# A change to a kernel

A Trainium2 kernel in raw Bass. Each change is traced through the code before it is run; then its result is given, and at the end why.

## The inputs

From the reference program:

~~~python
D_MODEL = 1024
BATCH = 1
SEQ = 2048
DEPTH = 1
CHUNK = 64
N_META = 16
HEAD_DIM = 64
N_Q_HEADS = 16
N_KV_HEADS = 2
Q_PER_KV = N_Q_HEADS // N_KV_HEADS
ATTN_WIDTH = N_Q_HEADS * HEAD_DIM
KV_WIDTH = N_KV_HEADS * HEAD_DIM
WINDOW = 128
WINDOW_CHUNKS = WINDOW // CHUNK
ROT_DIM = HEAD_DIM // 4
ROPE_THETA = 500000.0
POOL_WINDOWS = (2, 4, 8, 16)
N_POOL_GROUPS = len(POOL_WINDOWS)
POOL_WIDTH = D_MODEL
POOL_GROUP_DIM = POOL_WIDTH // N_POOL_GROUPS
MIX_WIDTH = ATTN_WIDTH + POOL_WIDTH
SPLIT_SIZES = (ATTN_WIDTH, KV_WIDTH, KV_WIDTH, ATTN_WIDTH, POOL_WIDTH, POOL_WIDTH)
IN_WIDTH = sum(SPLIT_SIZES)
SPLIT_POINTS = tuple(int(s) for s in np.cumsum(SPLIT_SIZES)[:-1])
EPS = 1e-6
NEG_INF = -1e30
kernel_name = "hymba_swa_sink_pool_hybrid"
_drawn_inputs = setup_inputs
def setup_inputs(seed: int = 0) -> dict:
    key = jax.random.key(seed)
    ks = jax.random.split(key, 9)
    f32 = jnp.float32
    x = jax.random.normal(ks[0], (BATCH, SEQ, D_MODEL), f32)
    meta_tokens = jax.random.normal(ks[1], (N_META, D_MODEL), f32)
    norm_gain = 1.0 + 0.02 * jax.random.normal(ks[2], (DEPTH, D_MODEL), f32)
    w_in = jax.random.normal(ks[3], (DEPTH, D_MODEL, IN_WIDTH), f32) * (D_MODEL ** -0.5)
    attn_sinks = jax.random.normal(ks[4], (DEPTH, N_Q_HEADS), f32)
    w_pool = jax.random.normal(ks[5], (DEPTH, N_POOL_GROUPS, POOL_GROUP_DIM, POOL_GROUP_DIM), f32) * (POOL_GROUP_DIM ** -0.5)
    pool_scale = 1.0 + 0.1 * jax.random.normal(ks[6], (DEPTH, POOL_WIDTH), f32)
    w_out = jax.random.normal(ks[7], (DEPTH, MIX_WIDTH, D_MODEL), f32) * (MIX_WIDTH ** -0.5)
    final_norm_gain = 1.0 + 0.02 * jax.random.normal(ks[8], (D_MODEL,), f32)
    return {"x": x, "meta_tokens": meta_tokens, "norm_gain": norm_gain, "w_in": w_in,
            "attn_sinks": attn_sinks, "w_pool": w_pool, "pool_scale": pool_scale,
            "w_out": w_out, "final_norm_gain": final_norm_gain}
def setup_inputs(seed=0):
    import zlib
    import numpy as np
    out = dict(_drawn_inputs(seed))
    spreads = {}
    factors = {'meta_tokens': 2.77, 'norm_gain': 5.472, 'attn_sinks': 8.0, 'final_norm_gain': 2.996}
    for name, (base, spread) in spreads.items():
        noise = np.random.default_rng([zlib.crc32(name.encode()), seed]).standard_normal(out[name].shape)
        drawn = base * np.exp(spread * noise) if base else spread * noise
        out[name] = jnp.asarray(drawn.astype(out[name].dtype))
    for name, factor in factors.items():
        out[name] = (out[name] * factor).astype(out[name].dtype)
    return out
~~~

## The kernel

This version passes the check below. Parts that the changes do not touch are left out, as marked.

~~~python
from contextlib import ExitStack
import numpy as np
import concourse.bass as bass
from concourse import mybir
F32 = mybir.dt.float32
F32R = mybir.dt.float32r
ACT = mybir.ActivationFunctionType
ALU = mybir.AluOpType
AXX = mybir.AxisListType.X
P = 128
D = 1024
KT = D // P
SEQ = 2048
META = 16
CH = 64
HD = 64
HALVES = 2
TOK = SEQ // HALVES
NTT = TOK // P
NCH = TOK // CH
TB = 512
NTB = TOK // TB
HT = 8
PT = 8
NG = 4
KEYS = META + 2 * CH
KPITCH = KEYS + META
META0 = 2 * CH
EPS = 1e-6
SOFTMAX_STEPS = 3
WARM = 20
# ... lines 32 to 38 stand in the diff
TPG = NTT // TG
# ... lines 40 to 47 stand in the diff
        arena = ctx.enter_context(nc.sbuf_tensor("arena", [P, (229344 - base - 64) // 4], F32))
        cursor = [base]
        def at(offset, name, shape, dt=F32):
            return nc.alloc_sbuf_tensor_at(name, shape, dt, offset=offset)
        def place(name, shape, dt=F32):
            size = 4 * int(np.prod(shape[1:]))
            offset = cursor[0]
            cursor[0] += (size + 31) // 32 * 32
            return at(offset, name, shape, dt), offset
        zh, zh_at = place("zh", [P, NTT, KT, P], F32R)
        zl, zl_at = place("zl", [P, NTT, KT, P], F32R)
        rows_in = [at(offset + 4 * TPG * D, name, [P, TPG, D]) for name, offset in (("rows0", zh_at), ("rows1", zl_at))]
# ... lines 60 to 72 stand in the diff
        swapped = at(pool_at + 12288, "swapped", [P, TOK])
        junk = at(pool_at + 12288, "junk", [P, D])
        r_at = cursor[0]
        pth, pth_at = place("pth", [P, 2, TB], F32R)
        ptl, _ = place("ptl", [P, 2, TB], F32R)
        probs = at(pth_at, "probs", [P, 4, 2 * KEYS])
        ptm, _ = place("ptm", [P, TB], F32R)
        qh, _ = place("qh", [P, HT * CH], F32R)
        ql, _ = place("ql", [P, HT * CH], F32R)
        kmask, _ = place("kmask", [P, 2, CH])
        km, _ = place("km", [P, META])
        kms, _ = place("kms", [P, META])
        kmm, _ = place("kmm", [P, 2, META])
        vm, _ = place("vm", [P, META])
        vmm, _ = place("vmm", [P, 2 * META])
        mprod, _ = place("mprod", [P, 2 * P])
        assert cursor[0] <= r_at + 4 * 4096
        xr = at(r_at, "xr", [P, 4, D])
        cursor[0] = r_at + 4 * 4096
        ubuf, u_at = place("ubuf", [P, PRE + TOK])
        rotsrc = at(u_at, "rotsrc", [P, TOK])
# ... lines 94 to 101 stand in the diff
        vl, _ = place("vl", [P, 4, HD], F32R)
        vmeta, _ = place("vmeta", [P, P], F32R)
        ident, _ = place("ident", [P, P])
        halo, _ = place("halo", [P, PT, META])
        zm, _ = place("zm", [P, KT, 2, META], F32R)
        cst, _ = place("cst", [P, 32])
        rotm, _ = place("rotm", [P, 2, META])
        stat, _ = place("stat", [P, 72])
        small, _ = place("small", [P, 16])
        assert cursor[0] <= 229344, cursor[0]
        sinks, pscale = cst[:, 10:18], cst[:, 18:26]
        wh, wl = wsplit[:, :, 0, :], wsplit[:, :, 1, :]
# ... lines 114 to 119 left out
        ps = ctx.enter_context(nc.psum_tensor("ps", [P, 8, TB], F32))
        OB, SPARE, PB = 4, 5, (6, 7)
        def sem(name):
            return ctx.enter_context(nc.semaphore(name))
# ... lines 124 to 128 left out
        rot_tab = sem("rot_tab")
# ... lines 130 to 136 left out
        z_ssq, z_std, z_rstd, z_norm, z_t, z_hi, z_lo = (sem("z_" + n) for n in ("ssq", "std", "rstd", "norm", "t", "hi", "lo"))
        w_hi, w_lo, c_used = sem("w_hi"), sem("w_lo"), sem("c_used")
        pb_done = [sem(f"pb_done{i}") for i in range(2)]
        pb_free = [sem(f"pb_free{i}") for i in range(2)]
        rot_in, rot_sw, rot_sin, rot_cos, rot_done = (sem("rot_" + n) for n in ("in", "sw", "sin", "cos", "done"))
        v_in, v_t, v_tok = sem("v_in"), sem("v_t"), sem("v_tok")
        vmm_r, vm_t, vm_hi, vm_done = sem("vmm_r"), sem("vm_t"), sem("vm_hi"), sem("vm_done")
        m_prod, m_sb, m_done, m_ev = sem("m_prod"), sem("m_sb"), sem("m_done"), sem("m_ev")
        km_sw, km_chain, km_done = sem("km_sw"), sem("km_chain"), sem("km_done")
        tanh_r = sem("tanh_r")
        s_done, s_mask, s_max, s_negm, s_sarg, s_exp = (sem("s_" + n) for n in ("done", "mask", "max", "negm", "sarg", "exp"))
        d_sum, d_rcp, p_ready, t_done = sem("d_sum"), sem("d_rcp"), sem("p_ready"), sem("t_done")
        pt_hi, pt_lo = sem("pt_hi"), sem("pt_lo")
# ... lines 150 to 162 stand in the diff
            return BLOCKS * h + A_TILES + GROUP_BLOCKS * g + r
        def block_c(h, tg, e):
            return BLOCKS * h + A_TILES + B_BLOCKS + C_STEPS * tg + e
        def use_a(h, a):
            return USES * h + a
        def use_b(h, g, r):
            return USES * h + A_TILES + GROUP_BLOCKS * g + r
        LAST_BLOCK = BLOCKS * HALVES - 1
# ... lines 171 to 178 stand in the diff
            elif not isinstance(pos, int) or pos > 2:
                eng.wait_ge(pb_done[1], USES * h + pos - 1)
            elif h > 0:
                slot_free_c(eng, h - 1, TG, pos)
        def slot_free_c(eng, h, tg, e):
            if not isinstance(e, int) or e >= 2:
                eng.wait_ge(c_used, (TG * h + tg) * (C_STEPS - 1) + e - 1)
            elif tg == 0:
                eng.wait_ge(pb_done[1], USES * (h + 1) + e - 1)
            elif e == 0:
# ... lines 189 to 197 stand in the diff
            def load(b, slot, src, size=1024, slot_first=False):
# ... lines 199 to 209 stand in the diff
                if h > 0:
                    for a in range(2):
                        load(block_a(h, a), a, wa[a])
# ... lines 213 to 223 stand in the diff
                            load(block_c(h, tg, 2 * i + slot), slot, wo[2 * i + slot])
            for t in range(TPG):
                sp.wait_ge(f_out, NTT * (HALVES - 1) + TPG + t + 1)
                sp.dma_start(out[HALVES - 1, TPG + t], rows[1][:, t, :]).then_inc(out_last, 16)
            sp.wait_ge(out_last, 16 * TPG)
        @block.gpsimd
        def _(pool):
            gp = nc.gpsimd
# ... lines 232 to 236 left out
            gp.memset(kl[:, :, :].bitcast(F32), 0.0).then_inc(s_done, CREDIT)
            gp.memset(vh[:, :, :].bitcast(F32), 0.0).then_inc(o_gate, CREDIT)
            gp.memset(vl[:, :, :].bitcast(F32), 0.0).then_inc(o_done, CREDIT)
            def load_tables(h):
                gp.dma_start(cos_t[:, :], rot[h, 0]).then_inc(rot_tab, 16)
                gp.dma_start(sin_t[:, :], rot[h, 1]).then_inc(rot_tab, 16)
            def store_rows(h, tg):
# ... lines 244 to 249 stand in the diff
                    gp.dma_start(xr[:, t - 4, :], x[h, t]).then_inc(x_in[t - 4], 16)
                if h == 0:
# ... lines 252 to 260 left out
                if h == 0:
# ... lines 262 to 277 left out
                    for kv in range(2):
                        last = gp.tensor_tensor(vmm[:, META * kv:META * kv + META], vm[:, :], cst[:, kv:kv + 1].to_broadcast([P, META]), ALU.mult)
# ... lines 280 to 286 left out
                with pool.Fori(0, NCH // 2) as pair:
                    for slot in range(2):
# ... lines 289 to 298 left out
                        gp.tensor_copy(kh[:, :, keys], kmask[:, :, :]).then_inc(ks_hi, 1)
                        settle(pool)
                        pool.wait_ge(qs_hi, n + 1)
                        gp.tensor_tensor(ql[:, :].rearrange("p (j t) -> p j t", t=CH), qk[:, c, 1:1 + HT, :],
                                         qh[:, :].bitcast(F32).rearrange("p (j t) -> p j t", t=CH), ALU.subtract).then_inc(qs_lo, 1)
# ... lines 304 to 310 stand in the diff
                pool.wait_ge(pb_done[1], USES * (h + 1))
                pool.wait_ge(o_done, NCH * (h + 1) + CREDIT)
                gp.dma_start(gainf[:, :], gain_f).then_inc(gf_in, 16)
                if h + 1 < HALVES:
                    gp.dma_start(gainn[:, :], gain_n).then_inc(gn_in, 16)
                    load_tables(h + 1)
                for tg in range(TG):
                    for t in range(TPG):
                        pool.wait_ge(c_used, (TG * h + tg) * (C_STEPS - 1) + 3 * t + 1)
                        gp.dma_start(rows_in[tg][:, t, :], x[h, TPG * tg + t]).then_inc(res_in, 16)
                        if tg == 0 and h + 1 < HALVES:
                            pool.wait_ge(c_used, (TG * h + tg) * (C_STEPS - 1) + 3 * t + 2)
                            gp.dma_start(xr[:, t, :], x[h + 1, t]).then_inc(x_in[t], 16)
# ... lines 324 to 331 left out
        def _(act):
            sc = nc.scalar
            def split_hi(h, pos, slot, size=1024):
                if isinstance(pos, tuple):
                    b = block_c(h, *pos)
                    slot_free_c(act, h, *pos)
                else:
                    b = BLOCKS * h + pos
                    slot_free(act, h, pos)
                act.wait_ge(w_in[slot], 8 * (b - slot + 2))
                sc.activation(wh[:, slot, 0:size], wraw[:, slot, 0:size], ACT.Copy).then_inc(w_hi, 1)
            def square(src, junk, acc):
                return sc.activation(junk, src, ACT.Square, scale=1.0 / 32.0, accum_out=acc)
            def z_head(h, t):
                if h == 0 and t < 4:
                    act.wait_ge(x_first[t], 16)
                else:
                    act.wait_ge(x_in[t % 4], 16 * (2 * h + t // 4))
                square(xr[:, t % 4, :], junk[:, :], ssq[:, t % 4:t % 4 + 1]).then_inc(z_ssq, 1)
                act.wait_ge(z_ssq, NTT * h + t + 1)
                sc.activation(std[:, t % 4:t % 4 + 1], ssq[:, t % 4:t % 4 + 1], ACT.Sqrt, bias=epst).then_inc(z_std, 1)
# ... lines 353 to 359 stand in the diff
                square(rows[t // TPG][:, t % TPG, :], spill, f_ss[:, t % 4:t % 4 + 1]).then_inc(f_ssq, 1)
                act.wait_ge(f_ssq, k + 1)
                sc.activation(f_sd[:, t % 4:t % 4 + 1], f_ss[:, t % 4:t % 4 + 1], ACT.Sqrt, bias=epst).then_inc(f_std, 1)
# ... lines 363 to 381 stand in the diff
                def to_rotary(h, a, r):
                    for tb in range(NTB):
                        act.wait_ge(pb_done[tb], use_a(h, a) + 1)
# ... lines 385 to 430 left out
                def tanh(use, tb):
                    act.wait_ge(pb_done[tb], use + 1)
                    sc.activation(wsum[:, tb * TB:tb * TB + TB], ps[:, PB[tb], :], ACT.Tanh, scale=0.5).then_inc(tanh_r, 1)
                with act.Fori(0, HT) as j:
                    split_hi(h, 3 + 2 * j, 1)
                    to_rotary(h, 2 + 2 * j, (1 + HT) * h + 1 + j)
                    split_hi(h, 4 + 2 * j, 0)
                    for tb in range(NTB):
                        tanh(use_a(h, 3 + 2 * j), tb)
# ... lines 440 to 446 stand in the diff
                                i = sc.activation(probs[:, u, kv * KEYS:kv * KEYS + KEYS], ps[:, u, kv * KEYS:kv * KEYS + KEYS], ACT.Exp,
                                                  bias=negm[:, 2 * u + kv:2 * u + kv + 1], scale=SCALE,
                                                  accum_out=den[:, 2 * u + kv:2 * u + kv + 1])
                            if u == 0:
                                act.wait_ge(s_sarg, n + 1)
# ... lines 452 to 461 stand in the diff
                                if tb == 0:
                                    act.wait_ge(u_halo, (1 + PT) * h + 1 + 2 * g + sub + h)
# ... lines 464 to 470 stand in the diff
                            copy_meta(2 + 2 * g + sub)
                        slot = sub % 2
                        lo_p, hi_p = slot * CH, slot * CH + CH
                        act.wait_ge(o_done, n + CREDIT)
                        sc.activation(vh[lo_p:hi_p, 0:4:3, :], vtok[lo_p:hi_p, 2 * g + sub // 2, :].rearrange("p (k d) -> p k d", k=2),
                                      ACT.Copy).then_inc(vw_hi, 1)
                        act.wait_ge(t_done, n + 1)
                        for kv in range(2):
                            sc.activation(pth[:, kv, :], ps[:, kv, :], ACT.Copy).then_inc(pt_hi, 1)
# ... lines 480 to 487 stand in the diff
                act.wait_ge(o_gate, NCH * h + NCH // TG + CREDIT)
                sc.activation(gsh[:, 0, :], gates[:, 0, 0:TB], ACT.Copy).then_inc(gs_hi, 1)
# ... lines 490 to 495 stand in the diff
                        split_hi(h, (tg, e + 1), 1 - slot)
                        gated_hi(tg, e + 1, 1 - slot)
# ... lines 498 to 516 left out
        def _(dve):
            ve = nc.vector
            def split_lo(b, slot, size=1024):
                dve.wait_ge(w_hi, b + 1)
                ve.tensor_tensor(wl[:, slot, 0:size], wraw[:, slot, 0:size], wh[:, slot, 0:size].bitcast(F32), ALU.subtract).then_inc(w_lo, 1)
# ... lines 522 to 526 left out
            def z_head(h, t):
                i = t % 4
                dve.wait_ge(z_std, NTT * h + t + 1)
                ve.reciprocal(rstd[:, i:i + 1], std[:, i:i + 1]).then_inc(z_rstd, 1)
                dve.wait_ge(z_rstd, NTT * h + t + 1)
                ve.scalar_tensor_tensor(xr[:, i, :], xr[:, i, :], rstd[:, i:i + 1], gainn[:, :], ALU.mult, ALU.mult).then_inc(z_norm, 1)
# ... lines 533 to 539 stand in the diff
                i = t % 4
                dve.wait_ge(f_std, k + 1)
                ve.reciprocal(f_rs[:, i:i + 1], f_sd[:, i:i + 1]).then_inc(f_rstd, 1)
                dve.wait_ge(f_rstd, k + 1)
                row = rows[t // TPG][:, t % TPG, :]
                gain = (gainf, gainf1)[t // TPG]
# ... lines 546 to 559 stand in the diff
                        z_tail(h, t)
                SWAP = [(i + 8) % 16 if i < 16 else i for i in range(32)]
# ... lines 562 to 595 left out
                if h == 0:
                    dve.wait_ge(zm_step, 6)
                    ve.tensor_tensor(zm[:, :, 1, :], ps[:, SPARE, 0:KT * META].rearrange("p (k t) -> p k t", t=META), zm[:, :, 0, :].bitcast(F32), ALU.subtract).then_inc(zm_step, 1)
                split_lo(block_a(h, 2), 0)
                dve.wait_ge(rot_tab, 32 * (h + 1))
                swap((1 + HT) * h)
                if h == 0:
# ... lines 603 to 608 stand in the diff
                else:
                    for t in range(TPG, NTT):
                        final_rows(h - 1, t)
                if h == 0:
                    dve.wait_ge(vm_hi, 1)
                    ve.tensor_tensor(vmeta[64:96, :], ps[0:32, SPARE, 0:P], vmeta[0:32, :].bitcast(F32), ALU.subtract).then_inc(vm_done, 1)
# ... lines 615 to 623 left out
                with dve.Fori(0, NG) as g:
                    for sub in range(4):
# ... lines 626 to 639 left out
                        if sub in (1, 2):
                            ut = PT * h + 2 * g + sub - 1
                            dve.wait_ge(u_in, 2 * ut + 2)
                            if h == 0:
                                dve.wait_ge(m_ev, 2 + ut + 1)
                            hold()
# ... lines 646 to 652 stand in the diff
                        if h > 0 and sub < 2:
                            dve.wait_ge(u_halo, 1 + PT + 1 + 2 * g + sub)
                            ve.tensor_copy(ubuf[:, PRE - META:PRE], halo[:, 2 * g + sub, :]).then_inc(u_halo, 1)
                        pr = probs[:, :, :].rearrange("p u (k s) -> p (u k) s", k=2)
                        for half in range(2):
                            heads = slice(4 * half, 4 * half + 4)
                            dve.wait_ge(s_exp, 2 * n + half + 1)
                            ve.tensor_tensor(dsum[:, heads], den[:, heads], esink[:, heads], ALU.add).then_inc(d_sum, 1)
                            dve.wait_ge(d_sum, 2 * n + half + 1)
# ... lines 662 to 671 stand in the diff
                                     (2 * HT + 2 * PT) * h + 2 * HT + 2 * (2 * g + sub - 2) + tb + 1, tb)
                        gate_tile(0)
# ... lines 674 to 676 left out
                        ve.tensor_tensor(vl[lo_p:hi_p, 0:4:3, :], vtok[lo_p:hi_p, 2 * g + sub // 2, :].rearrange("p (k d) -> p k d", k=2),
                                         vh[lo_p:hi_p, 0:4:3, :].bitcast(F32), ALU.subtract).then_inc(vw_lo, 1)
                        if h == 0 and sub < 2:
                            meta_sum(ubuf[:, PRE - META:PRE], 2 + 2 * g + sub)
                        for kv in range(2):
                            dve.wait_ge(pt_hi, 4 * n + kv + 1)
                            ve.tensor_tensor(ptl[:, kv, :], ps[:, kv, :], pth[:, kv, :].bitcast(F32), ALU.subtract)
                        dve.wait_ge(pt_hi, 4 * n + 4)
                        ve.tensor_tensor(ptm[32:64, :], ps[0:32, 2, :], ptm[0:32, :].bitcast(F32), ALU.subtract).then_inc(pt_lo, 1)
                        gate_tile(1)
# ... lines 687 to 700 stand in the diff
                    ve.tensor_tensor(gsl[:, slot, :], gates[:, e, tg * TB:tg * TB + TB], gsh[:, slot, :].bitcast(F32), ALU.subtract).then_inc(gs_lo, 1)
                def add_rows(tg, t):
# ... lines 703 to 735 left out
        def _(pe):
            te = nc.tensor
            def rhs_z(z, tb, k):
                return z[:, tb * (TB // P):(tb + 1) * (TB // P), k, :]
            def project_k0():
                pe.wait_ge(w_hi, block_a(h, 0) + 1)
                for pair in range(2):
                    cols = slice(2 * P * pair, 2 * P * (pair + 1))
# ... lines 744 to 750 left out
                for k in range(KT):
                    last = te.matmul(ps[:, 0, :], wh[:, 0, k * P:k * P + P], rhs_z(zl, 0, k), start=False, stop=k == KT - 1)
                last.then_inc(pb_done[0], 1)
            def project(slot, tb, k0, k1, bank=None):
                bank = tb if bank is None else bank
                for k in range(k0, k1):
# ... lines 757 to 759 left out
                    last = te.matmul(ps[:, PB[bank], :], w_l, rhs_z(zh, tb, k), start=False, stop=k == KT - 1)
# ... lines 761 to 763 left out
            def project_meta(slot):
                for k in range(KT):
                    last = te.matmul(ps[0:2 * META, SPARE, 0:2 * P], zm[:, k, :, :].rearrange("p l t -> p (l t)"),
                                     wsplit[:, slot, :, k * P:k * P + P], start=k == 0, stop=k == KT - 1)
                last.then_inc(m_prod, 1)
            def turn_meta(count):
                pe.wait_ge(m_sb, count + 1)
                for l in range(2):
                    last = te.matmul(ps[:, SPARE, 2 * P:2 * P + 2 * META], mprod[0:2 * META, l * P:l * P + P],
                                     ident[0:2 * META, 0:2 * META], start=l == 0, stop=l == 1)
# ... lines 774 to 797 stand in the diff
                    for tb in range(NTB):
                        bank_free(tb)
                        project(slot, tb, 0, KT)
                pe.wait_ge(z_lo, NTT * h + 1)
# ... lines 802 to 810 left out
                if h == 0:
                    pe.wait_ge(zm_step, 4)
                    for k in range(KT):
                        last = te.transpose(ps[:, SPARE, k * META:k * META + META], meta_rows[:, k * P:k * P + P], ident[0:META, 0:META])
# ... lines 815 to 834 left out
                for m in range(NTT):
                    last = te.transpose(ps[:, m // 4, (m % 4) * P:(m % 4) * P + P], wsum[:, m * P:m * P + P], ident[:, :])
# ... lines 837 to 850 left out
                with pe.Fori(0, NG) as g:
                    for sub in range(4):
# ... lines 853 to 855 left out
                        for u in range(4):
# ... lines 857 to 861 left out
                            last = te.matmul(so, q_l, k_h, start=False, stop=True)
                        last.then_inc(s_done, 1)
                        pe.wait_ge(w_lo, block_b(h, g, sub) + 1)
                        ut = PT * h + 2 * g + sub
                        def bank_free(tb):
# ... lines 867 to 873 stand in the diff
                            pe.wait_ge(m_ev, 2 + 2 * g + sub)
                            project_meta(slot)
# ... lines 876 to 882 left out
                        for u in range(4):
                            last = te.transpose(ps[0:32, 2, u * P:u * P + P], probs[:, u, META0:KPITCH], ident[:, :])
# ... lines 885 to 890 left out
                        pe.wait_ge(o_gate, n + CREDIT)
                        ob = ps[:, OB, :]
                        for kv in range(2):
                            v_h = vh[:, 2 * kv:2 * kv + 2, :].rearrange("p a d -> p (a d)")
                            v_l = vl[:, 2 * kv:2 * kv + 2, :].rearrange("p a d -> p (a d)")
                            te.matmul(ob, v_h, pth[:, kv, :], start=kv == 0, stop=False)
# ... lines 897 to 914 stand in the diff
                        if tg == 0 and first:
# ... lines 916 to 918 left out
                        for t in ts:
# ... lines 920 to 927 left out
                            for dh in range(2):
# ... lines 929 to 932 left out
                                last = te.matmul(co, g_l, w_h, start=False, stop=final)
# ... lines 934 to 945 left out
                    else:
# ... lines 947 to 953 stand in the diff
    ang = np.arange(META + SEQ, dtype=np.float32)[None, :] * inv[:, None]
    cos, sin = np.cos(ang).astype(np.float32), np.sin(ang).astype(np.float32)
    c = np.ones((HD, META + SEQ), np.float32)
    s = np.zeros((HD, META + SEQ), np.float32)
# ... lines 958 to 960 left out
def kernel(x, meta_tokens, norm_gain, w_in, attn_sinks, w_pool, pool_scale, w_out, final_norm_gain):
# ... lines 962 to 966 left out
    u0 = g0 + HT * P
    p0 = u0 + PT * P
    def tiles(cols):
        t = w[:, np.stack(cols)]
        return np.ascontiguousarray(t.reshape(KT, P, len(cols), P).transpose(2, 1, 0, 3).reshape(len(cols), P, KT * P))
    cols = [np.arange(k0, k0 + P), np.arange(v0, v0 + P)]
    for j in range(HT):
        cols += [q0 + pairs[j], g0 + pairs[j]]
# ... lines 975 to 984 stand in the diff
    consts[:HD, 0] = 1.0
    consts[HD:, 1] = 1.0
    consts[:, 2:6] = [0.5, 0.25, 0.125, 0.0625]
# ... lines 988 to 995 left out
    rot = np.stack([np.stack([t[:, META + h * TOK:META + (h + 1) * TOK] for t in (cos, sin)]) for h in range(HALVES)])
    rot_meta = np.stack([cos[:, :META], sin[:, :META]], axis=1)
# ... lines 998 to 1004 stand in the diff
    }
# ... lines 1006 to 1015 left out
~~~

## The check

Each version is built for the chip and then run in the instruction-level simulator with its race detector on. The run must end, and the outputs must be finite and agree with the reference within bounds. A version can fail by a data race, a semaphore race, a deadlock, NaN or inf, wrong values, a read of memory that it has not written, or a refusal by the build. The simulator fills memory that was never written with NaN and refuses most reads of bytes that still belong to an earlier tile. The race detector takes semaphore waits and drains, with what follows from them, as order. Queue order serves between TensorE's matmuls and transposes, except in the row-tile case below; on another engine it does not order a compute instruction's write after an earlier compute instruction's read, whatever the distance. It also counts as data races, when nothing orders them, two engines on one PSUM bank and 32-partition quadrant, reads included; two matmuls from different row tiles of one tiling mode into one bank and quadrant; and two Pool instructions in which different Q7 cores both read or both write the same 16 partitions, the cores being counted from each operand's start partition. A wait on an engine's compute instruction covers its earlier compute instructions. Most reads of SBUF or PSUM bytes last written under another tensor's name are refused, padding included.

## Change 1, to the kernel above

~~~diff
--- before.py
+++ after.py
@@ -32,7 +32,7 @@
 SCALE = HD ** -0.5
 PRE = 32
 A_TILES = 2 + 2 * HT
-GROUP_BLOCKS = 6
+GROUP_BLOCKS = 4
 B_BLOCKS = NG * GROUP_BLOCKS
 C_STEPS = HT + PT
 TG = 2
@@ -40,8 +40,9 @@
 C_BLOCKS = TG * C_STEPS
 BLOCKS = A_TILES + B_BLOCKS + C_BLOCKS
 USES = A_TILES + B_BLOCKS
-FREES = HT + 4 * NG
-def build(nc, x, meta, wa, wb, wp, wo, gain_n, gain_f, consts, ident_d, rot, rot_meta, out):
+FREES = HT + 2 * NG
+def build(nc, x, meta, wa, wu, wb, wp, wo, gain_n, gain_f, consts, ident_d, rot, rot_meta, out):
+    wc = nc.dram_tensor("wc", (NG, 2, P, KT * P), F32, kind="Internal").ap()
     ctx = ExitStack()
     with ctx:
         base = 16512
@@ -60,13 +61,18 @@
         gates, g_at = place("gates", [P, HT, TOK])
         rows = [rows_in[0], at(g_at, "rows1_out", [P, TPG, D])]
         gainf1 = at(g_at + 4 * TOK * (HT - 1), "gainf1", [P, D])
+        cu_at = g_at + 4 * D
+        cuh = at(cu_at, "cuh", [P, 4, D], F32R)
+        cul = at(cu_at + 16 * D, "cul", [P, 4, D], F32R)
+        curaw = at(cu_at + 32 * D, "curaw", [P, 4, D])
+        cout = at(cu_at + 48 * D, "cout", [P, 2, 2, D])
         meta_rows = at(g_at, "meta_rows", [META, D])
         qk, qk_at = place("qk", [P, NCH, 1 + HT, CH])
         gates = at(g_at, "gates_all", [P, HT + PT, TOK])
         wraw, _ = place("wraw", [P, 2, 1024])
         wsplit, _ = place("wsplit", [P, 2, 2, 1024], F32R)
-        plh, pool_at = place("plh", [P, 2, TOK], F32R)
-        pll, _ = place("pll", [P, 2, TOK], F32R)
+        pooled, pool_at = place("pooled", [P, 2, TOK])
+        cursor[0] = pool_at + 16 * TOK
         cos_t = at(pool_at, "cos_t", [P, TOK])
         sin_t = at(pool_at + 4096, "sin_t", [P, TOK])
         gainn = at(pool_at + 8192, "gainn", [P, D])
@@ -94,8 +100,11 @@
         gsh = at(u_at, "gsh", [P, 2, TB], F32R)
         wsum, wsum_at = place("wsum", [P, META + TOK])
         gsl = at(wsum_at, "gsl", [P, 2, TB], F32R)
+        cph = at(u_at, "cph", [P, 2, 2 * 2 * P], F32R)
+        cpl = at(wsum_at, "cpl", [P, 2, 2 * 2 * P], F32R)
         vtok, vtok_at = place("vtok", [P, NTT, P])
         gainf = at(vtok_at, "gainf", [P, D])
+        cpraw = at(vtok_at, "cpraw", [P, 2, 2 * 2 * P])
         kh, _ = place("kh", [P, 2, KPITCH], F32R)
         kl, _ = place("kl", [P, 2, KPITCH], F32R)
         vh, _ = place("vh", [P, 4, HD], F32R)
@@ -150,13 +159,19 @@
         o_done, o_gate = sem("o_done"), sem("o_gate")
         qs_hi, qs_lo, ks_m, ks_hi, qs_ready = sem("qs_hi"), sem("qs_lo"), sem("ks_m"), sem("ks_hi"), sem("qs_ready")
         vw_hi, vw_lo = sem("vw_hi"), sem("vw_lo")
-        u_in, u_sum, u_pool, u_hi, u_lo, u_halo = (sem("u_" + n) for n in ("in", "sum", "pool", "hi", "lo", "halo"))
+        u_in, u_sum, u_pool, u_halo = (sem("u_" + n) for n in ("in", "sum", "pool", "halo"))
         gs_hi, gs_lo, gs_first = sem("gs_hi"), sem("gs_lo"), sem("gs_first")
         c_done, h_add = sem("c_done"), sem("h_add")
         f_ssq, f_std, f_rstd, f_out = sem("f_ssq"), sem("f_std"), sem("f_rstd"), sem("f_out")
         zero_r = sem("zero_r")
         eps_r = sem("eps_r")
         psc_r = sem("psc_r")
+        cu_in = [sem(f"cu_in{i}") for i in range(4)]
+        cp_in = [sem(f"cp_in{i}") for i in range(2)]
+        cu_hi, cu_lo, cp_hi, cp_lo = sem("cu_hi"), sem("cu_lo"), sem("cp_hi"), sem("cp_lo")
+        cm_done, cm_sb = sem("cm_done"), sem("cm_sb")
+        wc_out = [sem(f"wc_out{i}") for i in range(2)]
+        p_gate = sem("p_gate")
         def block_a(h, a):
             return BLOCKS * h + a
         def block_b(h, g, r):
@@ -171,8 +186,13 @@
         CREDIT = 1
         def settle(eng):
             eng.wait_ge(const_in, 32)
-        def z_bank(t):
+        def z_bank(h, t):
+            if h == 0 and t < 4:
+                return 4 + 2 * (t % 2)
             return PB[0] if t == 3 else 2 * (t % 3)
+        def composed(eng):
+            for parity in range(2):
+                eng.wait_ge(wc_out[parity], 16 * 2 * NG // 2)
         def slot_free(eng, h, pos):
             if isinstance(pos, int) and pos == 2:
                 eng.wait_ge(pb_done[0], USES * h + 2)
@@ -189,9 +209,6 @@
                 eng.wait_ge(c_used, (TG * h + tg) * (C_STEPS - 1))
             else:
                 eng.wait_ge(c_done, (TG * h + tg) * TPG)
-        SMALL = 256
-        def size_b(r):
-            return SMALL if r >= 4 else 1024
         block = ctx.enter_context(nc.Block())
         @block.sync
         def _(sp):
@@ -199,11 +216,24 @@
                 if not slot_first:
                     sp.wait_ge(w_lo, b - 1)
                 sp.dma_start(wraw[:, slot, 0:size], src).then_inc(w_in[slot], 16)
+            def load_pool(g):
+                if g >= 2:
+                    sp.wait_ge(cp_lo, g - 1)
+                sp.dma_start(cpraw[:, g % 2, :], wp[g]).then_inc(cp_in[g % 2], 16)
+                for ct in range(2):
+                    i = 2 * g + ct
+                    if i >= 4:
+                        sp.wait_ge(cu_lo, i - 3)
+                    sp.dma_start(curaw[:, i % 4, :], wu[g, ct]).then_inc(cu_in[i % 4], 16)
+            load_pool(0)
             sp.dma_start(xr[:, 0, :], x[0, 0]).then_inc(x_first[0], 16)
             sp.dma_start(xr[:, 1, :], x[0, 1]).then_inc(x_first[1], 16)
             sp.dma_start(gainn[:, :], gain_n).then_inc(gn_first, 16)
+            load_pool(1)
             for t in range(2, 4):
                 sp.dma_start(xr[:, t, :], x[0, t]).then_inc(x_first[t], 16)
+            load_pool(2)
+            load_pool(3)
             load(0, 0, wa[0], slot_first=True)
             load(1, 1, wa[1], slot_first=True)
             for h in range(HALVES):
@@ -213,11 +243,13 @@
                 with sp.Fori(1, A_TILES // 2) as i:
                     for slot in range(2):
                         load(block_a(h, 2 * i + slot), slot, wa[2 * i + slot])
+                if h == 0:
+                    composed(sp)
                 with sp.Fori(0, NG) as g:
-                    for r in range(4):
-                        load(block_b(h, g, r), r % 2, wb[g, r])
                     for r in range(2):
-                        load(block_b(h, g, 4 + r), r, wp[g, r], SMALL)
+                        load(block_b(h, g, r), r, wc[g, r])
+                    for r in range(2):
+                        load(block_b(h, g, 2 + r), r, wb[g, r])
                 for tg in range(TG):
                     with sp.Fori(0, C_STEPS // 2) as i:
                         for slot in range(2):
@@ -244,6 +276,10 @@
                 with pool.Fori(0, TPG) as t:
                     pool.wait_ge(f_out, NTT * h + TPG * tg + t + 1)
                     gp.dma_start(out[h, TPG * tg + t], rows[tg][:, t, :]).then_inc(out_done[tg], 16)
+            for g in range(NG):
+                pool.wait_ge(cm_sb, 2 * g + 2)
+                for dt in range(2):
+                    gp.dma_start(wc[g, dt], cout[:, g % 2, dt, :]).then_inc(wc_out[g % 2], 16)
             for h in range(HALVES):
                 for t in range(4, NTT):
                     pool.wait_ge(z_t, NTT * h + t - 4 + 1)
@@ -304,7 +340,7 @@
                         settle(pool)
                         pool.wait_ge(ks_hi, n + 1)
                         gp.tensor_tensor(kl[:, :, keys], kmask[:, :, :], kh[:, :, keys].bitcast(F32), ALU.subtract).then_inc(qs_ready, 1)
-                pool.wait_ge(pb_free[1], FREES * (h + 1) - 2 + CREDIT)
+                pool.wait_ge(pb_free[0], FREES * (h + 1) + CREDIT)
                 pool.wait_ge(gs_hi, C_BLOCKS * h + 1)
                 gp.tensor_tensor(gsl[:, 0, :], gates[:, 0, 0:TB], gsh[:, 0, :].bitcast(F32), ALU.subtract).then_inc(gs_first, 1)
                 pool.wait_ge(vw_lo, NCH * (h + 1))
@@ -353,7 +389,7 @@
             def z_tail(h, t):
                 act.wait_ge(z_t, NTT * h + t + 1)
                 sc.activation(zh[:, t, :, :].rearrange("p k t -> p (k t)"),
-                              ps[:, z_bank(t):z_bank(t) + 2, :].rearrange("p b n -> p (b n)"), ACT.Copy).then_inc(z_hi, 1)
+                              ps[:, z_bank(h, t):z_bank(h, t) + 2, :].rearrange("p b n -> p (b n)"), ACT.Copy).then_inc(z_hi, 1)
             def final_stats(h, t, spill=junk[:, :]):
                 k = NTT * h + t
                 act.wait_ge(h_add, k + 1)
@@ -363,19 +399,42 @@
             def copy_meta(count):
                 act.wait_ge(m_prod, count + 1)
                 sc.activation(mprod[0:2 * META, :], ps[0:2 * META, SPARE, 0:2 * P], ACT.Copy).then_inc(m_sb, 1)
+            def turned_hi(g):
+                for ct in range(2):
+                    i = 2 * g + ct
+                    if i >= 4:
+                        act.wait_ge(cm_done, 2 * (g - 1))
+                    act.wait_ge(cu_in[i % 4], 16 * (i // 4 + 1))
+                    sc.activation(cuh[:, i % 4, :], curaw[:, i % 4, :], ACT.Copy).then_inc(cu_hi, 1)
+            def copy_product(g):
+                if g >= 2:
+                    act.wait_ge(wc_out[g % 2], 16 * 2 * (g // 2))
+                for part in range(2):
+                    act.wait_ge(cm_done, 2 * g + part + 1)
+                    sc.activation(cout[:, g % 2, :, part * TB:part * TB + TB].rearrange("p d (k c) -> p k d c", c=P),
+                                  ps[:, 2 * part:2 * part + 2, :].rearrange("p b (j d c) -> p (b j) d c", d=2, c=P),
+                                  ACT.Copy).then_inc(cm_sb, 1)
             for h in range(HALVES):
                 if h == 0:
                     act.wait_ge(eps_r, 1)
                     sc.activation(f_sd[:, 3:4], epst, ACT.Sqrt)
+                    turned_hi(0)
                     z_head(0, 0)
                     z_head(0, 1)
+                    turned_hi(1)
+                    z_tail(0, 0)
+                    z_tail(0, 1)
+                    copy_product(0)
                     z_head(0, 2)
-                    z_tail(0, 0)
                     z_head(0, 3)
-                    z_tail(0, 1)
-                    split_hi(0, 0, 0)
+                    turned_hi(2)
+                    copy_product(1)
                     z_tail(0, 2)
                     z_tail(0, 3)
+                    turned_hi(3)
+                    copy_product(2)
+                    split_hi(0, 0, 0)
+                    copy_product(3)
                 else:
                     for t in range(4):
                         z_tail(h, t)
@@ -440,7 +499,7 @@
                 with act.Fori(0, NG) as g:
                     for sub in range(4):
                         n = NCH * h + 4 * g + sub
-                        split_hi(h, A_TILES + GROUP_BLOCKS * g + sub + 1, (sub + 1) % 2, size_b(sub + 1))
+                        split_hi(h, A_TILES + GROUP_BLOCKS * g + sub + 1, (sub + 1) % 2)
                         act.wait_ge(s_negm, n + 1)
                         for u in range(4):
                             for kv in range(2):
@@ -452,10 +511,6 @@
                                 sc.activation(esink, sarg, ACT.Exp)
                             elif u % 2 == 1:
                                 i.then_inc(s_exp, 1)
-                        if sub in (1, 2):
-                            ut = PT * h + 2 * g + sub - 1
-                            act.wait_ge(u_pool, ut + 1)
-                            sc.activation(plh[:, sub - 1, :], wsum[:, META:META + TOK], ACT.Copy).then_inc(u_hi, 1)
                         def copy_out(tb):
                             if sub < 2:
                                 act.wait_ge(pb_done[tb], use_b(h, g, sub) + 1)
@@ -464,7 +519,7 @@
                                 sc.activation(ubuf[:, PRE + tb * TB:PRE + tb * TB + TB], ps[:, PB[tb], :], ACT.Copy).then_inc(u_in, 1)
                             else:
                                 if sub == 2 and tb == 0:
-                                    act.wait_ge(u_lo, PT * h + 2 * g + 2)
+                                    act.wait_ge(u_pool, PT * h + 2 * g + 2)
                                 tanh(use_b(h, g, sub), tb)
                         copy_out(0)
                         if h == 0 and sub < 2:
@@ -480,8 +535,6 @@
                         sc.activation(ptm[0:32, :], ps[0:32, 2, :], ACT.Copy).then_inc(pt_hi, 1)
                         sc.activation(ptm[64:96, :], ps[0:32, 2, :], ACT.Copy).then_inc(pt_hi, 1)
                         copy_out(1)
-                    split_hi(h, A_TILES + GROUP_BLOCKS * g + 5, 1, SMALL)
-                    split_hi(h, A_TILES + GROUP_BLOCKS * g + 6, 0)
                 def gated_hi(tg, e, slot):
                     slot_free_c(act, h, tg, e)
                     sc.activation(gsh[:, slot, :], gates[:, e, tg * TB:tg * TB + TB], ACT.Copy).then_inc(gs_hi, 1)
@@ -490,6 +543,7 @@
                 act.wait_ge(o_gate, NCH * (h + 1) + CREDIT)
                 act.wait_ge(pb_free[0], FREES * (h + 1) + CREDIT)
                 act.wait_ge(pb_free[1], FREES * (h + 1) + CREDIT)
+                act.wait_ge(p_gate, PT * (h + 1))
                 for tg in range(TG):
                     last_group = h + 1 == HALVES and tg + 1 == TG
                     def step(e, slot):
@@ -533,7 +587,7 @@
             def z_tail(h, t):
                 dve.wait_ge(z_hi, NTT * h + t + 1)
                 ve.tensor_tensor(zl[:, t, :, :].rearrange("p k t -> p (k t)"),
-                                 ps[:, z_bank(t):z_bank(t) + 2, :].rearrange("p b n -> p (b n)"),
+                                 ps[:, z_bank(h, t):z_bank(h, t) + 2, :].rearrange("p b n -> p (b n)"),
                                  zh[:, t, :, :].rearrange("p k t -> p (k t)").bitcast(F32), ALU.subtract).then_inc(z_lo, 1)
             def final_rows(h, t):
                 k = NTT * h + t
@@ -546,14 +600,36 @@
                 if t == TPG:
                     dve.wait_ge(gf_in, 32 * (h + 1))
                 ve.scalar_tensor_tensor(row, row, f_rs[:, i:i + 1], gain[:, :], ALU.mult, ALU.mult).then_inc(f_out, 1)
+            def map_split(g):
+                if g >= 2:
+                    dve.wait_ge(cm_done, 2 * (g - 1))
+                dve.wait_ge(cp_in[g % 2], 16 * (g // 2 + 1))
+                ve.tensor_copy(cph[:, g % 2, :], cpraw[:, g % 2, :]).then_inc(cp_hi, 1)
+                dve.wait_ge(cp_hi, g + 1)
+                ve.tensor_tensor(cpl[:, g % 2, :], cpraw[:, g % 2, :], cph[:, g % 2, :].bitcast(F32), ALU.subtract).then_inc(cp_lo, 1)
+            def turned_lo(g):
+                for ct in range(2):
+                    i = 2 * g + ct
+                    dve.wait_ge(cu_hi, i + 1)
+                    ve.tensor_tensor(cul[:, i % 4, :], curaw[:, i % 4, :], cuh[:, i % 4, :].bitcast(F32), ALU.subtract).then_inc(cu_lo, 1)
+            map_split(0)
+            turned_lo(0)
             dve.wait_ge(gn_first, 16)
-            for t in range(4):
-                z_head(0, t)
+            z_head(0, 0)
+            z_head(0, 1)
+            map_split(1)
+            turned_lo(1)
             z_tail(0, 0)
             z_tail(0, 1)
-            split_lo(0, 0)
+            z_head(0, 2)
+            z_head(0, 3)
+            map_split(2)
+            turned_lo(2)
             z_tail(0, 2)
             z_tail(0, 3)
+            map_split(3)
+            turned_lo(3)
+            split_lo(0, 0)
             for h in range(HALVES):
                 if h > 0:
                     for t in range(4):
@@ -603,6 +679,8 @@
                     meta_sum(km[:, :], 0)
                     dve.wait_ge(m_ev, 1)
                     ve.stream_shuffle(kms[:, :], km[:, :], SWAP).then_inc(km_sw, 1)
+                if h == 0:
+                    composed(dve)
                 rotate((1 + HT) * h, qk[:, :, 0, :])
                 if h == 0:
                     meta_sum(vm[:, :], 1)
@@ -646,7 +724,9 @@
                             ve.tensor_tensor_scan(wsum[:, :], ubuf[:, META:PRE + TOK], ubuf[:, bass.ds(META - (2 << g), META + TOK)], 0.0,
                                                   ALU.add, ALU.subtract).then_inc(u_sum, 1)
                             dve.wait_ge(u_sum, ut + 1)
-                            ve.scalar_tensor_tensor(wsum[:, META:META + TOK], wsum[:, META:META + TOK], cst[:, bass.ds(2 + g, 1)],
+                            if sub == 1:
+                                dve.wait_ge(p_gate, PT * h + 2 * g)
+                            ve.scalar_tensor_tensor(pooled[:, sub - 1, :], wsum[:, META:META + TOK], cst[:, bass.ds(2 + g, 1)],
                                                     ubuf[:, PRE:PRE + TOK], ALU.mult, ALU.subtract).then_inc(u_pool, 1)
                             if h == 0:
                                 ve.tensor_copy(halo[:, 2 * g + sub - 1, :], ubuf[:, TOK + PRE - META:TOK + PRE]).then_inc(u_halo, 1)
@@ -662,10 +742,7 @@
                             ve.reciprocal(rden[:, heads], dsum[:, heads]).then_inc(d_rcp, 1)
                             dve.wait_ge(d_rcp, 2 * n + half + 1)
                             ve.tensor_tensor(pr[:, heads], pr[:, heads], rden[:, heads].unsqueeze(2).to_broadcast([P, 4, KEYS]), ALU.mult).then_inc(p_ready, 1)
-                        if sub in (1, 2):
-                            dve.wait_ge(u_hi, ut + 1)
-                            ve.tensor_tensor(pll[:, sub - 1, :], wsum[:, META:META + TOK], plh[:, sub - 1, :].bitcast(F32), ALU.subtract).then_inc(u_lo, 1)
-                        split_lo(block_b(h, g, sub + 1), (sub + 1) % 2, size_b(sub + 1))
+                        split_lo(block_b(h, g, sub + 1), (sub + 1) % 2)
                         def gate_tile(tb):
                             if sub >= 2:
                                 silu(gates[:, HT + 2 * g + sub - 2, tb * TB:tb * TB + TB], None,
@@ -687,14 +764,12 @@
                         dve.wait_ge(o_done, n + 1 + CREDIT)
                         gslice = gates[:, 0:HT, bass.ds((4 * g + sub) * CH, CH)]
                         ve.scalar_tensor_tensor(gslice, ps[:, OB, :].rearrange("p (j t) -> p j t", t=CH), 0.5, gslice, ALU.mult, ALU.mult).then_inc(o_gate, 1)
-                    split_lo(block_b(h, g, 5), 1, SMALL)
-                    for dt in range(2):
-                        if dt == 1:
-                            split_lo(block_b(h, g, 6), 0)
-                        for tb in range(NTB):
-                            dve.wait_ge(pb_done[tb], use_b(h, g, 4 + dt) + 1)
-                            gt = gates[:, HT + 2 * g + dt, tb * TB:tb * TB + TB]
-                            ve.scalar_tensor_tensor(gt, ps[:, PB[tb], :], stat[:, bass.ds(56 + 2 * g + dt, 1)], gt, ALU.mult, ALU.mult).then_inc(pb_free[tb], 1)
+                        if sub >= 2:
+                            i = 2 * g + sub - 2
+                            for tb in range(NTB):
+                                dve.wait_ge(pb_free[tb], FREES * h + HT + i + 1 + CREDIT)
+                            ve.scalar_tensor_tensor(gates[:, HT + i, :], pooled[:, sub - 2, :], stat[:, bass.ds(56 + i, 1)],
+                                                    gates[:, HT + i, :], ALU.mult, ALU.mult).then_inc(p_gate, 1)
                 def gated_lo(tg, e, slot):
                     b = C_BLOCKS * h + C_STEPS * tg + e
                     dve.wait_ge(gs_hi, b + 1)
@@ -774,24 +849,55 @@
                 last.then_inc(m_done, 1)
             def z_transpose(h, t):
                 pe.wait_ge(z_norm, NTT * h + t + 1)
-                if t == 6:
+                if h == 0 and t in (2, 3):
+                    pe.wait_ge(z_lo, t - 1)
+                elif t == 6:
                     pe.wait_ge(rot_in, 2 * (1 + HT) * h + 1)
                 elif t > 3:
                     pe.wait_ge(z_lo, NTT * h + t - 2)
+                    if h == 0:
+                        pe.wait_ge(cm_sb, 2 * NG)
                 elif h > 0:
                     pe.wait_ge(h_add, NTT * h - TPG + t + 1)
                 for k in range(KT):
-                    last = te.transpose(ps[:, z_bank(t) + k // 4, (k % 4) * P:(k % 4) * P + P], xr[:, t % 4, k * P:k * P + P], ident[:, :])
+                    last = te.transpose(ps[:, z_bank(h, t) + k // 4, (k % 4) * P:(k % 4) * P + P], xr[:, t % 4, k * P:k * P + P], ident[:, :])
                 last.then_inc(z_t, 1)
             pe.wait_ge(zero_r, 1)
             with pe.Fori(0, WARM // 4):
                 for _ in range(4):
                     te.matmul(ps[:, SPARE, 0:2 * KEYS], kh[:, 0, 0:P], kh[:, :, :].rearrange("p k s -> p (k s)")[:, 0:2 * KEYS], start=True, stop=True)
             pe.wait_ge(ident_in, 16)
+            def product(g):
+                pe.wait_ge(cp_lo, g + 1)
+                for part in range(2):
+                    if g > 0:
+                        pe.wait_ge(cm_sb, 2 * (g - 1) + part + 1)
+                    for ct in range(2):
+                        i = 2 * g + ct
+                        if part == 0:
+                            pe.wait_ge(cu_lo, i + 1)
+                        m_h, m_l = (w[:, g % 2, ct * 2 * P:(ct + 1) * 2 * P] for w in (cph, cpl))
+                        for k in range(4 * part, 4 * part + 4):
+                            u_h, u_l = (w[:, i % 4, k * P:k * P + P] for w in (cuh, cul))
+                            po = ps[:, k // 2, k % 2 * 2 * P:(k % 2 + 1) * 2 * P]
+                            te.matmul(po, u_h, m_h, start=ct == 0 and k % 2 == 0, stop=False)
+                            te.matmul(po, u_h, m_l, start=False, stop=False)
+                            last = te.matmul(po, u_l, m_h, start=False, stop=ct == 1 and k % 2 == 1)
+                    last.then_inc(cm_done, 1)
             for h in range(HALVES):
-                for t in range(4):
-                    z_transpose(h, t)
-                if h > 0:
+                if h == 0:
+                    product(0)
+                    z_transpose(0, 0)
+                    z_transpose(0, 1)
+                    product(1)
+                    z_transpose(0, 2)
+                    z_transpose(0, 3)
+                    product(2)
+                    product(3)
+                    pe.wait_ge(cm_sb, 2 * NG - 1)
+                else:
+                    for t in range(4):
+                        z_transpose(h, t)
                     pe.wait_ge(h_add, NTT * h)
                 def tile_a(a, slot, bank_free):
                     pe.wait_ge(w_lo, block_a(h, a) + 1)
@@ -867,7 +973,7 @@
                             if sub in (1, 2):
                                 pe.wait_ge(u_in, 2 * (ut - 1) + tb + 1)
                             else:
-                                pe.wait_ge(pb_free[tb], FREES * h + HT + 4 * g + sub // 3 + CREDIT)
+                                pe.wait_ge(pb_free[tb], FREES * h + HT + 2 * g + sub // 3 + CREDIT)
                         bank_free(0)
                         project(slot, 0, 0, KT)
                         if h == 0 and sub < 2:
@@ -897,18 +1003,6 @@
                             te.matmul(ob, v_h, ptl[:, kv, :], start=False, stop=False)
                             te.matmul(ob, v_l, pth[:, kv, :], start=False, stop=False)
                         te.matmul(ob, vmeta[0:96, :], ptm[0:96, :], start=False, stop=True).then_inc(o_done, 1)
-                    for dt in range(2):
-                        pe.wait_ge(w_lo, block_b(h, g, 4 + dt) + 1)
-                        pe.wait_ge(u_lo, PT * h + 2 * g + 2)
-                        for tb in range(NTB):
-                            pe.wait_ge(pb_free[tb], FREES * h + HT + 4 * g + 2 + dt + CREDIT)
-                            mo = ps[:, PB[tb], :]
-                            for ct in range(2):
-                                m_h, m_l = wh[:, dt, ct * P:ct * P + P], wl[:, dt, ct * P:ct * P + P]
-                                te.matmul(mo, m_h, plh[:, ct, tb * TB:tb * TB + TB], start=ct == 0, stop=False)
-                                te.matmul(mo, m_h, pll[:, ct, tb * TB:tb * TB + TB], start=False, stop=False)
-                                last = te.matmul(mo, m_l, plh[:, ct, tb * TB:tb * TB + TB], start=False, stop=ct == 1)
-                            last.then_inc(pb_done[tb], 1)
                 for tg in range(TG):
                     def step(e, slot, first=False, final=False, ts=range(TPG)):
                         pe.wait_ge(w_lo, block_c(h, tg, e) + 1)
@@ -947,7 +1041,7 @@
                         for ts in ([0, 1], [2], [3]):
                             step(C_STEPS - 2, 0, ts=ts)
                             step(C_STEPS - 1, 1, final=True, ts=ts)
-_INS = ["x", "meta", "wa", "wb", "wp", "wo", "gain_n", "gain_f", "consts", "ident", "rot", "rot_meta"]
+_INS = ["x", "meta", "wa", "wu", "wb", "wp", "wo", "gain_n", "gain_f", "consts", "ident", "rot", "rot_meta"]
 def rotary_tables():
     half = HD // 4 // 2
     inv = (np.float32(500000.0) ** (-np.arange(half, dtype=np.float32) * np.float32(2.0 / (HD // 4)))).astype(np.float32)
@@ -975,10 +1069,10 @@
     wa = tiles(cols)
     cols = []
     for g in range(NG):
-        for first in (u0, p0):
-            cols += [np.arange(first + (2 * g + i) * P, first + (2 * g + i + 1) * P) for i in range(2)]
-    wb = tiles(cols).reshape(NG, 4, P, KT * P)
-    wp = np.ascontiguousarray(np.asarray(w_pool)[0].reshape(NG, 2, P, 2, P).transpose(0, 3, 2, 1, 4).reshape(NG, 2, P, 2 * P))
+        cols += [np.arange(p0 + (2 * g + i) * P, p0 + (2 * g + i + 1) * P) for i in range(2)]
+    wb = tiles(cols).reshape(NG, 2, P, KT * P)
+    wu = np.ascontiguousarray(w[:, u0:p0].T.reshape(NG, 2, P, D))
+    wp = np.ascontiguousarray(np.asarray(w_pool)[0].reshape(NG, 2, P, 2 * P).transpose(0, 2, 1, 3).reshape(NG, P, 4 * P))
     rows = np.concatenate(pairs + [HT * P + np.arange(PT * P)])
     wo = np.ascontiguousarray(np.asarray(w_out)[0][rows].reshape(C_STEPS, P, D))
     consts = np.zeros((P, 32), np.float32)
@@ -998,7 +1092,7 @@
     arrays = {
         "x": np.asarray(x)[0].reshape(HALVES, NTT, P, D),
         "meta": np.asarray(meta_tokens),
-        "wa": wa, "wb": wb, "wp": wp, "wo": wo,
+        "wa": wa, "wu": wu, "wb": wb, "wp": wp, "wo": wo,
         "gain_n": np.broadcast_to(np.asarray(norm_gain)[0], (P, D)),
         "gain_f": np.broadcast_to(np.asarray(final_norm_gain), (P, D)),
         "consts": consts, "ident": np.eye(P, dtype=np.float32), "rot": rot, "rot_meta": rot_meta,
~~~

### Trace

1. The diff in order.
   - Constants: GROUP_BLOCKS 6→4, so B_BLOCKS=16 and USES=34; FREES=8+8=16. `wc` is a new DRAM tensor.
   - SBUF: cuh, cul, curaw, cout at g_at+4096; `pooled` replaces plh/pll; cph on ubuf, cpl on wsum, cpraw on vtok.
   - Semaphores: u_hi/u_lo go; cu_*, cp_*, cm_*, wc_out, p_gate arrive. `z_bank` takes h.
   - SP: load_pool, composed, four B loads per group. Pool: wc stores; one wait becomes pb_free[0].
   - ACT and DVE: splits for the composition, product copies, plh/pll work removed, p_gate multiply added.
   - PE: product(g) added, mapping matmuls removed. Host: wu, wb and wp layouts.

2. Space. cuh covers g_at+4096..20480, cul ..36864, curaw ..53248, cout ..69632. gates plus qk hold 32768+36864=69632, an exact fit. meta_rows ends at 4096. `cursor[0] = pool_at + 16 * TOK` keeps the old 16384-byte pool area, so later addresses do not move. cph, cpl and cpraw are 4096 bytes each, within 4224, 4160 and 4096.

3. Composition algebra. In `product`, lhsT is wu[c, d-block k] and rhs is wp[c, ct*256..]. Bank k//2 holds two 256-column halves. `start=ct == 0 and k % 2 == 0` clears the bank once; the odd k then finds clear bits and overwrites, as the Trainium skill's PSUM page states for two groups in a bank. The copy maps (j d c) to cout[dt, k*128+c], the layout of a wraw tile. Pooling is linear over tokens, so mapping first is valid, meta columns included.

4. Does the startup deadlock? product(0) needs cp_lo 1 and cu_lo 1, 2, from DVE's first calls. ACT's turned_hi(2) waits cm_done 2 and cu_in[0] 32; SP sends that load after cp_lo 1 and cu_lo 1. copy_product(2) waits wc_out[0] 32, from Pool after cm_sb 2. product(3) waits cm_sb 5 and 6, from copy_product(2), which needs only product(2). Pool's last store waits cm_sb 8; the first four x tiles come from SP, so no printed cycle exists.

5. Buffer reuse in composition. curaw[0] is reloaded after cu_lo 1, which follows cu_hi 1. cuh[0] is rewritten after cm_done 2, after PE waited cu_lo 2. cul follows through cu_hi 5. cph waits cm_done 2. cout waits wc_out 32. No shared counter admits a partial pass: 32 is everything issued for g<2 of one parity. `composed` waits 64 per parity: 2 groups × 2 stores × 16. SP reads wc, and DVE writes qk and gates, only afterwards.

6. PSUM. Products use banks 0..3, early transposes 4..7. t=2 waits z_lo 1 and t=3 waits z_lo 2, matching banks 4/5 and 6/7. t=4 uses banks 2/3 and waits cm_sb 8. Bank 0 projection waits cm_sb 7, the read of g=3's banks 0/1. t=6 inherits that wait. These close.

7. B counts. Sub 0 waits pb_free HT+2g, sub 3 HT+2g+1; silu supplies two per group, 16 per half. Subs 1 and 2 wait u_in. At g=3, sub=3 the split position is 34, which equals block_c(h,0,0); its slot wait is pb_done[1] at USES*h+33, use 32, the last slot-0 user.

8. Removed ACT waits on u_pool. Does ACT overwrite ubuf too early? Its u_halo wait for sub=1 in h=0 is 2g+2, incremented by DVE's halo copy after the pooling op. In h=1 the restore copy plays that part. For wsum, tanh waits u_pool 2g+2. Both are ordered.

9. `pooled` inside a group. It is written at subs 1 and 2, after `dve.wait_ge(u_sum, ut + 1)`; that also covers DVE's earlier table reads. At sub 1 the wait p_gate ≥ 8h+2g covers both reads of the preceding group. The reads at subs 2 and 3 follow pb_free waits on DVE's later silu. The gate value is ordered by the same waits. ACT's C phase waits p_gate 8(h+1).

10. `pooled` at the half's end. It occupies pool_at..+8192: pooled[:,0] lies on cos_t, pooled[:,1] on sin_t at pool_at+4096. Earlier plh had PE as its last reader, and `pool.wait_ge(pb_done[1], USES * (h + 1))` then followed the mapping matmuls. Now the last reader is DVE, `ve.scalar_tensor_tensor(gates[:, HT + i, :], pooled[:, sub - 2, :], ...)` with g=3, sub=3, i=7. Who makes `load_tables(1)` follow it?

11. Pool's waits for h=0, all printed contiguously:
   - pb_free[0] ≥ 16+1: the last silu of tb 0, before the read.
   - gs_hi ≥ 1: ACT's first gsh copy, whose wait directly before it is o_gate ≥ 8+1; ACT's p_gate wait comes after that copy.
   - vw_lo ≥ 16: DVE's V split in sub 3, before the read.
   - pb_done[1] ≥ 34: PE's last projection, g=3 r=3. PE no longer waits on any pooled consumer.
   - o_done ≥ 16+1: PE's last attention output. DVE waits on this, then runs the o_gate multiply, then the i=7 multiply.
   
   None follows p_gate 8. Pool then sends gainf, gainn, cos_t and `gp.dma_start(sin_t[:, :], rot[h, 1])`. The DMA page of the Trainium skill lets completion semaphores order DMAs; gainf and gainn completions are not awaited and would not cover DVE anyway.

12. Is cos_t also exposed? pooled[:,0] is last read at sub 2, and vw_lo of sub 3 is a later DVE increment, so it is covered. gainn at pool_at+8192 no longer meets pooled. The sin_t write meets the i=7 read of pooled[:,1] with no order on every schedule. c_used waits come only after load_tables, so they cannot help.

13. Forecast. Composition, counts and banks hold on the printed lines. The one fault is the second-half sine table DMA written over pooled[:,1], unordered with DVE's final pool-gate multiply of half 0. The race detector should report that before any second-half value matters.

Verdict before the run: it fails with a data race (chance of passing: 5 in 100).

### Result

The version failed with a data race.

~~~text
RaceCondition: Single-core race (core 0)
WRITE(sin_t_67) without proper synchronization with prior op READ(pooled_65) which is DVE instruction #444, but this WRITE is only synchronized with DVE instructions through #441. The current op is SDMA packets on SWDGE queue 0 (qPoolDynamic) engines 0,1,2,3,4,5,6,7,8,9,10,11,12,13,14,15 (#21 on engine 0).
Prior Instruction I-2289 : DVE TensorScalarPtr out=[dt.float32@gates_all_62_set:R[DVE_tmp_2242][[16384, 128], [1, 1024]]] in=[dt.float32@pooled_65_set+1024:[[2048, 128], [1, 1024]], dt.float32@stat_105_set:R[DVE_tmp_2294][[72, 128], [1, 1]], dt.float32@gates_all_62_set:R[DVE_tmp_2242][[16384, 128], [1, 1024]]] op0=AluOpType.mult reverse0=False op1=AluOpType.mult reverse1=False apply_transpose=False is_tensor_scalar_addr=False is_scalar_tensor_tensor=True is_tensor_tensor_scan=False negate_second_output=False  update:S[p_gate]++1
Current Instruction I-516 :  PL DMACopy out=[dt.float32@sin_t_67_set:[[1024, 128], [1, 1024]]] in=[dt.float32@in_rot_set+393216:[[1024, 128], [1, 1024]]] queue=qPoolDynamic mode=Copy oob_is_err=True cce_op=AluOpType.bypass single_packet=False ant_dge_precooked=False  update:S[rot_tab]+=16
~~~

## Trying a fix

Steps 10 to 12 found this fault. The message ties the p_gate multiply reading `pooled` at +1024, DVE #444, to the `sin_t` write on `qPoolDynamic`, ordered only through DVE #441. Pool must wait for `p_gate` at `PT * (h + 1)` before `load_tables(h + 1)`.

~~~diff
--- before.py
+++ after.py
@@ -347,4 +347,5 @@
                 pool.wait_ge(pb_done[1], USES * (h + 1))
                 pool.wait_ge(o_done, NCH * (h + 1) + CREDIT)
+                pool.wait_ge(p_gate, PT * (h + 1))
                 gp.dma_start(gainf[:, :], gain_f).then_inc(gf_in, 16)
                 if h + 1 < HALVES:
~~~

Two multiplies in each of four groups give p_gate 8 per half, so the wait passes only after the i=7 read of pooled[:,1] and orders both table loads. Pool has already issued gs_first, and the last multiply needs only PE's o_done and DVE's own pb_free, so no cycle appears. Half 1 waits 16, which is reached. What remains is a second fault in the composition or the left-out lines that the first report hid. Chance of passing: 85 in 100.

The patched version passed the check.

The run confirms that ordering the table loads after half 0's last `p_gate` increment cures the fault in the simulator; the patched version was not run on a chip. The wait stands earlier than needed: `gainf` and `gainn` share no bytes with `pooled`, so their loads need no wait for the multiply, and in half 1 no table load follows the wait. "needs only PE's o_done and DVE's own pb_free" is false: DVE also waits for ACT's `pt_hi` first.

## Why change 1 failed

The rule is the check's own: a DMA's write must be ordered after the last read of its bytes by a compute instruction, by waits or drains and what follows from them. The Trainium skill's architecture page also calls unsynchronised access by parallel engines a real hazard. Before the change PE read last and its `pb_done[1]` covered that; the change kept the wait but moved the read to DVE. A chip could therefore multiply sine values into the last gate tile. Not run on a chip.

The trace in hindsight. The forecast was right, for the right cause. Steps 10 and 11 decided it, and both hold: they put `pooled[:,1]` on `sin_t`, named the last reader, and found that none of Pool's five waits follows it.

The message agrees with this pair. Its gate offset is in a register, but the read can only be the one with i=7: every earlier read of `pooled[:,1]` comes before the increment that makes vw_lo 16, and Pool waits for that.

In step 4, "which needs only product(2)" is false: `copy_product(2)` also waits for wc_out[0] at 32, as the same step says before, and comes after `turned_hi(3)` on ACT. Those need group 0's stores, `product(1)` and DVE's earlier splits, none of which waits for `product(3)`, so no cycle appears. The recount gives g_at+69632 as the end of the composition overlay, 64 per parity for `composed`, slot position 34 with wait 33, and p_gate 8.

The patched version has only the p_gate wait added, so what steps 4 to 9 found on deadlock, buffer reuse, banks and counts agrees with a pass in the simulator. Step 12's finding that the `cos_t` load was already covered by vw_lo 16 agrees with the message naming only `sin_t`.

To carry over. When a change moves the last read of a buffer from one engine to another, take each later writer of the overlaid bytes, a DMA included, and check that a wait or a drain, with what follows from it, orders the write after the new last read. A kept wait on the old reader's semaphore may now pass too early.
